# A change to a kernel

A Trainium2 kernel in raw Bass. Each change is traced through the code before it is run; then its result is given, and at the end why.

## The inputs

From the reference program:

~~~python
D_MODEL = 1024
BATCH = 1
SEQ = 256
DEPTH = 1
DEC_BATCH = 8
DEC_SEQ = 4
PAST_LEN = 2048
PAGE_SIZE = 128
A_HEADS = 8
A_HEAD_DIM = 64
A_WIDTH = A_HEADS * A_HEAD_DIM
DILATED = ((128, 1), (512, 4), (2048, 16))
WIN_MAX = max(w for w, _ in DILATED)
QB = 128
POOL_WINDOWS = (2, 4, 8, 16)
POOL_GROUPS = len(POOL_WINDOWS)
B_WIDTH = D_MODEL - A_WIDTH
POOL_GROUP_DIM = B_WIDTH // POOL_GROUPS
POOL_STATE = max(POOL_WINDOWS) - 1
MIX_IN = 3 * A_WIDTH + B_WIDTH
MIX_OUT = A_WIDTH + B_WIDTH
N_MEM = 256
X_HEADS = 4
X_HEAD_DIM = D_MODEL // X_HEADS
X_WIDTH = X_HEADS * X_HEAD_DIM
N_EXPERTS = 32
TOP_K = 4
D_FF = D_MODEL
SWIGLU_LIMIT = 7.0
SWIGLU_ALPHA = 1.702
MOE_BLOCK = 128
N_BUCKETS = 32
REL_MAX_DIST = WIN_MAX
RMS_EPS = 1e-6
NEG = -1e30
kernel_name = 'hybrid_dilated_pool_moe_decode_step'
_drawn_inputs = setup_inputs
def setup_inputs(seed: int = 0) -> dict:
    key = jax.random.key(seed)
    ks = iter(jax.random.split(key, 32))
    def nrm(shape, scale=1.0):
        return jax.random.normal(next(ks), shape, jnp.float32) * scale
    def gain(shape):
        return 1.0 + nrm(shape, 0.05)
    lb = min(WIN_MAX, PAST_LEN)
    return {
        'x_prompt': nrm((BATCH, SEQ, D_MODEL)),
        'x_sample': nrm((DEC_BATCH, DEC_SEQ, D_MODEL)),
        'cache_k_win': nrm((DEPTH, DEC_BATCH, lb, A_HEADS, A_HEAD_DIM)),
        'cache_v_win': nrm((DEPTH, DEC_BATCH, lb, A_HEADS, A_HEAD_DIM)),
        'state_pool': nrm((DEPTH, DEC_BATCH, POOL_STATE, B_WIDTH)),
        'cache_mem_k': nrm((DEPTH, DEC_BATCH, N_MEM, X_HEADS, X_HEAD_DIM)),
        'cache_mem_v': nrm((DEPTH, DEC_BATCH, N_MEM, X_HEADS, X_HEAD_DIM)),
        'mem_prompt': nrm((BATCH, N_MEM, D_MODEL)),
        'rel_bias': nrm((N_BUCKETS, A_HEADS), 0.5),
        'g_mix': gain((DEPTH, D_MODEL)),
        'w_in': nrm((DEPTH, D_MODEL, MIX_IN), D_MODEL ** -0.5),
        'w_pool': nrm((DEPTH, POOL_GROUPS, POOL_GROUP_DIM, POOL_GROUP_DIM), POOL_GROUP_DIM ** -0.5),
        'pool_scale': gain((DEPTH, B_WIDTH)),
        'w_out': nrm((DEPTH, MIX_OUT, D_MODEL), MIX_OUT ** -0.5),
        'g_mem': gain((DEPTH, D_MODEL)),
        'g_x': gain((DEPTH, D_MODEL)),
        'w_xq': nrm((DEPTH, D_MODEL, X_WIDTH), D_MODEL ** -0.5),
        'w_xk': nrm((DEPTH, D_MODEL, X_WIDTH), D_MODEL ** -0.5),
        'w_xv': nrm((DEPTH, D_MODEL, X_WIDTH), D_MODEL ** -0.5),
        'w_xo': nrm((DEPTH, X_WIDTH, D_MODEL), X_WIDTH ** -0.5),
        'g_ff': gain((DEPTH, D_MODEL)),
        'w_router': nrm((DEPTH, D_MODEL, N_EXPERTS), D_MODEL ** -0.5),
        'b_router': nrm((DEPTH, N_EXPERTS), 0.01),
        'w_gate_up': nrm((DEPTH, N_EXPERTS, D_MODEL, 2 * D_FF), D_MODEL ** -0.5),
        'b_gate_up': nrm((DEPTH, N_EXPERTS, 2 * D_FF), 0.01),
        'w_down': nrm((DEPTH, N_EXPERTS, D_FF, D_MODEL), D_FF ** -0.5),
        'b_down': nrm((DEPTH, N_EXPERTS, D_MODEL), 0.01),
        'g_final': gain((D_MODEL,)),
    }
def setup_inputs(seed=0):
    import zlib
    import numpy as np
    out = dict(_drawn_inputs(seed))
    spreads = {}
    factors = {'g_x': 3.142, 'b_gate_up': 8.0, 'b_down': 8.0}
    for name, (base, spread) in spreads.items():
        noise = np.random.default_rng([zlib.crc32(name.encode()), seed]).standard_normal(out[name].shape)
        drawn = base * np.exp(spread * noise) if base else spread * noise
        out[name] = __import__('jax').numpy.asarray(drawn.astype(out[name].dtype))
    for name, factor in factors.items():
        out[name] = (out[name] * factor).astype(out[name].dtype)
    return out
~~~

## The kernel

This version passes the check below. Parts that the changes do not touch are left out, as marked.

~~~python
import math
from contextlib import ExitStack
import concourse.bass as bass
import numpy as np
from concourse import mybir
P = 128
D = 1024
KC = D // P
SEQ, DEC_B, DEC_T = 256, 8, 4
NS = DEC_B * DEC_T
T = SEQ + NS
TOK = [(0, P), (P, P), (SEQ, NS)]
PAST = 2048
HEADS, HD = 8, 64
AW = HEADS * HD
# ... lines 16 to 25 left out
NEG = -1e30
EPS = 1e-6
BUCKETS = 32
TOEP = 384
# ... lines 30 to 41 left out
def constants():
    dist = 255 - np.arange(TOEP)
    count = (dist <= 128).astype(int) + (dist % 4 == 0) + (dist % 16 == 0)
    ok = (dist >= 0) & (count > 0)
    toep = bias_rows(dist, np.where(ok, np.log(np.maximum(count, 1)), NEG))
# ... lines 47 to 55 left out
    qb, qt = np.arange(NS)[None, :] // DEC_T, np.arange(NS)[None, :] % DEC_T
    fresh_mask = np.where((kb == qb) & (kt <= qt), np.where(kt == qt, math.log(3.0), 0.0), NEG)
# ... lines 58 to 67 left out
    return {
        "c_diag": diag,
        "c_xdiag": xdiag,
        "c_bias": np.concatenate([toep] + window + fresh, 1).astype(np.float32),
        "c_fresh": fresh_mask.astype(np.float32),
        "c_first": np.tile(first.reshape(1, 64), (P, 1)).astype(np.float32),
        "c_ident": np.eye(P, dtype=np.float32),
# ... lines 75 to 79 left out
def build(nc, i, o):
# ... lines 81 to 84 left out
    with ctx:
        def sb(name, shape, dt=f32):
            return ctx.enter_context(nc.sbuf_tensor(name, shape, dt))
        def sem(name):
            return ctx.enter_context(nc.semaphore(name))
        toep_dram = nc.dram_tensor("toep_dram", (HEADS, TOEP), f32, kind="Internal").ap()
# ... lines 91 to 100 left out
        ident = sb("ident", [P, P])
# ... lines 102 to 136 left out
        cb = mkTf[0:33, 0:TOEP + 10 * P]
        rb = mkTf[0:33, 1300:1308]
# ... lines 139 to 141 left out
        before = mkTf[:, 256:384]
# ... lines 143 to 148 left out
        toep_sb = att[0:HEADS, 8000:8000 + TOEP]
# ... lines 150 to 152 left out
        bsw = sb("bsw", [P, 3, DEC_T, HEADS])
        bfr = sb("bfr", [NS, DEC_B, DEC_T, HEADS])
        pp = sb("pp", [P, 4, DEC_T, HEADS])
        pr = sb("pr", [P, 4, DEC_T, HEADS])
# ... lines 157 to 211 left out
        bank = [ctx.enter_context(nc.psum_tensor(f"bank{b}", [P, 512], f32)) for b in range(8)]
        sx_bank = bank[7]
        jobs = []
        def add(*name):
            jobs.append(name)
        for t in range(3):
            for h in range(2):
                add("tr1", t, h)
        add("toep")
        for c in range(4):
            add("u", c)
        for c in range(3):
            add("qkv", 0, c)
        add("state"), add("qkv", 2)
        add("utp"), add("uts"), add("trq", 2), add("trk", 2), add("fresh", 0), add("fresh", 1), add("trq", 0), add("trk", 0)
        for c in range(3):
            add("qkv", 1, c)
# ... lines 229 to 235 stand in the diff
        FILL = {(b, lot): [] for b in range(DEC_B) for lot in range(2)}
        for t in range(2):
            for h in range(2):
                FILL[0, t].append(("trm", t, h))
        for n, (t, h) in enumerate([(0, 0), (0, 1), (1, 0), (1, 1)]):
            FILL[1 + n // 2, n % 2].append(("mk", t, h))
            FILL[3, n // 2].append(("trmk", t, h))
            FILL[3 + n, 1].append(("mv", t, h))
        for lot in range(2):
            for f in FILL[0, lot]:
                add(*f)
# ... lines 247 to 255 stand in the diff
                add(*f)
            add("qb", b, 3), add("o", b - 1), add("s", b, 0), add("s", b, 1)
# ... lines 258 to 265 stand in the diff
        add("pvt", DEC_B - 2), add("o", DEC_B - 1), add("out", 0, 0), add("out", 0, 1), add("pv", DEC_B - 1)
        add("out", 1, 0), add("out", 1, 1), add("pvt", DEC_B - 1), add("out", 2)
        for b in range(2):
            for m in range(2):
                add("trck", b, m, 0), add("trck", b, m, 1)
        for t in range(3):
            add("tr2", t, 0), add("tr2", t, 1)
        for c in range(8):
            add("xq", c)
        XUNITS = [(hp, qt) for hp in range(2) for qt in range(2)]
        CROSS = [("keys", 2), ("scores", 1), ("xs", 0), ("keys", 3), ("scores", 2), ("xs", 1), ("xpt", 0), ("keys", 4), ("scores", 3),
                 ("xo_", 0), ("keys", 5), ("scores", 4), ("xs", 2), ("xpt", 1), ("keys", 6), ("scores", 5), ("xo_", 1), ("keys", 7),
                 ("scores", 6), ("xs", 3), ("scores", 7), ("xpt", 2), ("xo_", 2)]
        for kind, n in CROSS:
            if kind == "keys":
                for m in range(2):
                    add("trck", n, m, 0), add("trck", n, m, 1)
            elif kind != "scores":
                add(kind, n)
        add("xpts"), add("xpt", 3), add("xo_", 3)
        for g in range(2):
            for h in range(2):
                add("pvx", g, h)
        for g in range(2):
# ... lines 290 to 296 stand in the diff
        bank_free = [sem(f"bank_free{b}") for b in range(TURN)]
        def place(name):
            n = number[name]
            return n % TURN, n // TURN
        def take(pe, *name):
            b, use = place(name)
            if use:
                pe.wait_ge(bank_free[b], use)
            return bank[b], bank_full[b]
        def product(eng, *name):
            b, use = place(name)
            eng.wait_ge(bank_full[b], use + 1)
            return bank[b], bank_free[b]
        def read_out(eng, *name):
            b, use = place(name)
            eng.wait_ge(bank_free[b], use + 1)
        loaded = {}
        def load(eng, name, out, in_):
            eng.dma_start(out, in_).then_inc(loaded[name], 16)
        for n in ("x0", "x1", "x2", "rel", "cbias", "cfresh", "cfirst", "ident", "before", "iota", "gcol", "wr",
                  "state", "wpool", "pscale", "toep", "mem", "expert", "diag", "xdiag", "braw0", "braw1", "braw2", "brow", "bdn",
# ... lines 318 to 328 left out
        late_k, late_v = sem("late_k"), sem("late_v")
# ... lines 330 to 365 left out
        most_in = sem("most_in")
        stored = {n: sem(f"stored_{n}") for n in ("copies", "kv", "pool", "mk", "mv", "y")}
        dve_done = sem("dve_done")
        act_done = sem("act_done")
        pool_done = sem("pool_done")
        onehot_in, pick_in, xe_in, xg_full, gc_in, uc_in, gu_in, sg_in, a_in, at_full, at_in, y_read = (
            sem(n) for n in ("onehot_in", "pick_in", "xe_in", "xg_full", "gc_in", "uc_in", "gu_in", "sg_in", "a_in", "at_full",
                             "at_in", "y_read"))
        gated_in, back_full, back_in, z_full, z_read = (sem(n) for n in ("gated_in", "back_full", "back_in", "z_full", "z_read"))
        xsum = sem("xsum")
        tall = sem("tall")
        hparts_in = sem("hparts_in")
        scale_in = sem("scale_in")
        rows_in = sem("rows_in")
        early_sum = sem("early_sum")
# ... lines 381 to 386 stand in the diff
        bank_z, bank_x = bank[5:7], bank[7]
        ROUTED = (0, 2, 1)
        BACK = [(0, 0), (2, None), (0, 1), (1, 0), (1, 1)]
        LAST = (2, 0, 1)
        KEEP = PAST - DEC_T
        pieces = []
        for b in range(DEC_B):
            for src, dst in (("cache_k_win", "k_win_sample"), ("cache_v_win", "v_win_sample")):
                for h in range(2):
                    pieces.append(tuple(ap.rearrange("s h d -> (s h d)").rearrange("(c j a n) -> c a j n", c=2, a=16, j=8)[h]
                                        for ap in (o[dst][0, b, 0:KEEP], i[src][0, b, DEC_T:PAST])))
        w_in = i["w_in"][0].rearrange("(k p) n -> k p n", p=P)
        def wch(name):
            return i[name][0].rearrange("(k p) n -> k p n", p=P)
# ... lines 401 to 411 stand in the diff
            load(sp, "gcol", gcol[:, :, :], i["g_all"])
            load(sp, "rel", rb[0:BUCKETS, :], i["rel_bias"])
            load(sp, "cbias", cb[:, 0:TOEP + 6 * P + 4 * NS], i["c_bias"])
            for k in range(KC):
                sp.dma_start(wide[:, k, :], w_in[k]).then_inc(wide_in[k], 16)
            load(sp, "cfresh", fmask[:, :], i["c_fresh"])
            load(sp, "state", state, i["state_pool"][0].rearrange("b s d -> (b s) d"))
            load(sp, "cfirst", bs, i["c_first"])
            load(sp, "wpool", wpool, i["w_pool"][0].rearrange("g c e -> c g e"))
            load(sp, "pscale", pscale[:, :], i["pool_scale_col"])
            load(sp, "iota", iota[:, :], i["c_iota"])
            def copy(n):
                for _ in range(n):
                    dst, src = pieces.pop(0)
                    sp.dma_start(dst, src).then_inc(stored["copies"], 16)
# ... lines 427 to 429 left out
            def slim_round(r):
# ... lines 431 to 434 left out
                for n, k in enumerate(LEAVES if r == 3 else range(KC)):
# ... lines 436 to 453 left out
            load(sp, "mem", hn[:, 0:2, :], i["mem_prompt"][0].rearrange("(p t) d -> p t d", p=P))
            load(sp, "diag", own, i["c_diag"])
            load(sp, "anti", anti, i["c_anti"])
            copy(COPIES.pop(0))
            sp.wait_ge(toep_out, 16)
            sp.wait_ge(squares, 5)
            skew = bass.AP(toep_dram.tensor, 0, [[1, P], [TOEP, HEADS], [1, SEQ]])
            load(sp, "toep", bias, skew)
            slim_first(range(6))
            copy(COPIES.pop(0))
            sp.wait_ge(w_read, 3)
            window(kwin[1], i["cache_k_win"], 1, k_in[1])
            sp.wait_ge(w_read, 5)
            window(kwin[0], i["cache_k_win"], 2, k_in[0])
            sp.wait_ge(w_read, 7)
            window(vwin, i["cache_v_win"], 0, v_in)
            sp.wait_ge(scored, 1)
            slim_first(range(6, KC))
            copy(COPIES.pop(0))
            for b in range(1, DEC_B):
                if 1 < b < DEC_B - 1:
                    sp.wait_ge(scored, b)
# ... lines 476 to 486 stand in the diff
                sp.dma_start(dst, i[name][0, b].rearrange("(p m) h d -> p m (h d)", p=P)).then_inc(s, 16)
            for b in range(4):
                cache_mem(cmem[b], "cache_mem_k", b, ck_in[b])
            copy(COPIES.pop(0))
            slim_round(3)
            bb, use = place(("pvt", DEC_B - 1))
            sp.wait_ge(bank_full[bb], use + 1)
            for b in range(4):
                cache_mem(cmem[4 + b], "cache_mem_v", b, cv_in[b])
            for s in range(3):
                load(sp, f"braw{s}", braw[32 * s:32 * s + 32, :], i["b_gate_up"][0])
            bb, use = place(("tr2", 1, 1))
            sp.wait_ge(bank_full[bb], use + 1)
            load(sp, "xdiag", xown, i["c_xdiag"])
            for b in range(4, DEC_B):
# ... lines 502 to 504 left out
                if b == 5:
                    copy(COPIES.pop(0))
# ... lines 507 to 511 left out
            copy(COPIES.pop(0))
            b, use = place(("xo_", 3))
            sp.wait_ge(bank_full[b], use + 1)
            load(sp, "before", before, i["c_before"])
            load(sp, "wr", wr, i["w_router"][0].rearrange("(p k) n -> p k n", k=KC))
            copy(COPIES.pop(0))
            b, use = place(("pvxt", 1))
            sp.wait_ge(bank_full[b], use + 1)
            load(sp, "bdn", bdn, i["b_down"][0])
            load(sp, "brow", brow, bass.AP(i["b_router"].tensor, 0, [[0, P], [1, EXPERTS]]))
            load(sp, "expert", expert1, i["c_expert"])
            sp.wait_ge(stored["mv"], 16)
            load(sp, "gfin", gfin, i["g_final_rows"])
# ... lines 525 to 530 left out
            def step0():
# ... lines 532 to 534 left out
                copy(COPIES.pop(0))
# ... lines 536 to 546 left out
            copy(len(pieces))
# ... lines 548 to 555 left out
            for c, t in enumerate(LAST):
# ... lines 557 to 563 left out
        def _(pool):
# ... lines 565 to 576 left out
            read_out(pool, "toep")
# ... lines 578 to 636 left out
                    pool.wait_ge(bf_in, 2 * part + h + 1)
                    src = hn[:, 1, c] if part == 0 else rest[:, c]
                    nc.gpsimd.tensor_tensor(rest[:, c], src, hparts[1][:, part, c], ALU.subtract).then_inc(left_in, 1)
            pool.wait_ge(left_in, 4)
            pool.wait_ge(stored["kv"], 64)
            pool.wait_ge(stored["pool"], 48)
            pool.wait_ge(stored["mk"], 16)
            pool.wait_ge(stored["mv"], 16)
        @block.scalar
        def _(act):
            A = nc.scalar.activation
            step = [0]
            def link(ins):
                step[0] += 1
                ins.then_inc(act_done, 1)
                act.wait_ge(act_done, step[0])
# ... lines 653 to 660 stand in the diff
                n = TOK[t][1]
                act.wait_ge(loaded[f"x{t}"], 16)
                root(t, n, x[0:n, t, :], hn[0:n, t, :])
            def rows_out(t):
                for c in range(3):
                    ps, s = product(act, "qkv", t, c)
                    A(qkvn[:, c, t, :], ps[:, :], ACT.Copy, scale=stat[:, 28 + t:29 + t] if c == 0 else stat[:, t:t + 1]).then_inc(s, 1)
            ps, s = product(act, "toep")
            A(toep_sb, ps[0:HEADS, 0:TOEP], ACT.Copy).then_inc(s, 1)
            act.wait_ge(loaded["mem"], 16)
            for t in range(2):
                root(3 + t, P, hn[:, t, :], att[:, 9024:10048])
            act.wait_ge(rooted, 1)
            rows_out(0)
            ps, s = product(act, "state")
# ... lines 676 to 680 left out
            def late_keys(b):
                act.wait_ge(k_in[b % 2], 64 * (b // 2 + 1))
                if b:
                    late_rows(kwin[b % 2][:, 8, :], kwin[b % 2], late_k)
                else:
                    late_rows(late_first, near_first, late_k)
            def late_values(b):
                act.wait_ge(v_in, 64 * (b + 1))
                late_rows(vwin[:, 8, :], vwin, late_v)
# ... lines 690 to 717 left out
            def unit_pt(u):
                w = 2 * P * (UNITS[u][1] + 1)
                ps, s = product(act, "pt", u)
# ... lines 721 to 725 left out
            def fill(name):
                kind, t, h = name
                ps, s = product(act, *name)
                if kind == "trm":
# ... lines 730 to 733 left out
                elif kind == "mk":
                    A(hn[:, t, 512 * h:512 * h + 512], ps[:, :], ACT.Copy, scale=stat[:, 3 + t:4 + t]).then_inc(s, 1)
                elif kind == "trmk":
# ... lines 737 to 777 left out
            for t, (t0, n) in enumerate(TOK):
# ... lines 779 to 807 left out
            for kind, n in CROSS:
                if kind == "keys":
                    act.wait_ge(xs_part, n - 1)
                    keys_in(n)
                elif kind == "xs":
                    prompt_exp(n)
                elif kind == "xpt":
# ... lines 815 to 818 left out
                elif kind == "xo_":
# ... lines 820 to 833 left out
            read_out(act, "xo", 0, 0), read_out(act, "xo", 0, 1)
            root(16, P, x[:, 0, :], hn[:, 0, :])
            read_out(act, "xo", 2)
# ... lines 837 to 845 left out
            read_out(act, "xo", 1, 1)
            A(hn[:, 1, 512:D], x[:, 1, 512:D], ACT.Square, accum_out=meansq[:, 17:18]).then_inc(early_sum, 1)
            read_out(act, "xo", 1, 0)
# ... lines 849 to 862 left out
            for t, (t0, n) in enumerate(TOK):
# ... lines 864 to 890 left out
            for c, t in enumerate(LAST):
# ... lines 892 to 895 left out
        def _(dve):
# ... lines 897 to 902 left out
            def inverse_root(col, n, count):
                dve.wait_ge(squares, count)
# ... lines 905 to 911 left out
            def norm(col, n, src, dst, count):
                inverse_root(col, n, count)
# ... lines 914 to 924 left out
            V.memset(rb[32:33, :], 1.0).then_inc(rb_rep, 1)
# ... lines 926 to 928 left out
            for t in range(2):
# ... lines 930 to 933 left out
                ins = V.tensor_scalar(rdiag[:, t, :], ident[:, :], stat[:, t:t + 1], None, ALU.mult)
# ... lines 935 to 937 left out
            V.tensor_copy(bsw[:, 0:2, :, :], sx_bank[:, 256:272].rearrange("p (k h) -> p k h", h=HEADS).unsqueeze(2).broadcast_to([P, 2, DEC_T, HEADS]))
            V.tensor_copy(bsw[:, 2, :, :], sx_bank[:, 272:304].rearrange("p (t h) -> p t h", h=HEADS))
            dve.wait_ge(loaded["cfresh"], 16)
            for b in range(DEC_B):
                ins = V.tensor_tensor(bfr[:, b, :, :], sx_bank[0:NS, 304:336].rearrange("p (t h) -> p t h", h=HEADS),
                                      fmask[:, 4 * b:4 * b + 4].unsqueeze(2).broadcast_to([NS, DEC_T, HEADS]), ALU.add)
# ... lines 944 to 954 left out
            for g, w in enumerate(POOLW):
# ... lines 956 to 971 left out
            for c in range(3):
                V.tensor_copy(rowsel[NS * c:NS * c + NS, :], ident[NS * c:NS * c + NS, NS * c:NS * c + NS])
# ... lines 974 to 980 left out
            def logits(u):
                hp, qt = UNITS[u]
                nk = P * (qt + 1)
                if u >= 2:
                    b_, use = place(("pt", u - 2))
# ... lines 986 to 1009 left out
            def shares(b):
                dve.wait_ge(zall, b + 1)
                link(V.reciprocal(zz, zz))
                V.tensor_tensor(pr[:, :, :, :].rearrange("p k t h -> p k (t h)"), pr[:, :, :, :].rearrange("p k t h -> p k (t h)"),
                                zz.unsqueeze(1).broadcast_to([P, 4, 32]), ALU.mult).then_inc(prob, 1)
            def keep(b):
                if b:
                    b_, use = place(("pvt", b - 1))
                    dve.wait_ge(bank_full[b_], use + 1)
                else:
                    dve.wait_ge(loaded["diag"], 16)
                ps, s = product(dve, "pv", b)
                V.tensor_tensor(kept, ps[:, :], own[:, 0:AW], ALU.mult).then_inc(s, 1)
            def row(b, t):
                kw, pd = kwin[b % 2], prod if b else prod_first
                ps, s = product(dve, "qb", b, t)
# ... lines 1026 to 1039 stand in the diff
            def largest_score(b):
                s = S_[b % 2]
                link(V.tensor_tensor(s, s, bsw[:, :, :, :], ALU.add))
                link(V.tensor_reduce(mx, s.rearrange("p k t h -> p (t h) k"), AX.X, ALU.max))
                V.tensor_tensor(mx[0:NS, :], mx[0:NS, :], bfr[:, b, :, :].rearrange("p t h -> p (t h)"), ALU.max).then_inc(scored, 1)
            for h in range(2):
                ps, s = product(dve, "fresh", h)
                dst = bfr[:, :, :, :].rearrange("p b t (c h) -> p h c (b t)", h=2)[:, h]
                V.tensor_tensor(dst, dst, ps[0:NS, 0:128].rearrange("p (c q) -> p c q", q=NS), ALU.add).then_inc(s, 1)
            for t in range(2):
# ... lines 1050 to 1055 stand in the diff
                read_out(dve, "fresh", h)
            largest_score(0)
# ... lines 1058 to 1063 stand in the diff
                if b > 1:
# ... lines 1065 to 1070 stand in the diff
                        dve.wait_ge(expd, 2)
                        share(0, 1, P)
                    if t < 3:
                        (shift, sums, shares)[t](b - 1)
                    if b >= 2 and t == 0:
                        keep(b - 2)
                    if t == 2:
                        logits(b)
                largest_score(b)
            dve.wait_ge(expd, 2 * DEC_B)
            share(DEC_B - 1, DEC_B, P * (UNITS[DEC_B - 1][1] + 1))
            shift(DEC_B - 1), keep(DEC_B - 2), sums(DEC_B - 1), shares(DEC_B - 1)
            for u in range(2):
                b_, use = place(("s", DEC_B - 1, u))
                dve.wait_ge(bank_full[b_], use + 1)
            link(V.memset(qm, 0.0))
# ... lines 1087 to 1103 left out
            for t, (t0, n) in enumerate(TOK):
# ... lines 1105 to 1130 left out
            for kind, n in CROSS:
                if kind == "keys":
                    dve.wait_ge(xs_part, n - 1)
                    keys_in(n)
                elif kind == "xs":
                    xmax(n)
                elif kind == "xpt" and n < 2:
# ... lines 1138 to 1151 left out
            def largest(t):
                n = TOK[t][1]
                ps, s = product(dve, "route", t)
                V.scalar_tensor_tensor(out=logit[0:n, t, :], in0=ps[0:n, 0:EXPERTS], scalar=stat[0:n, 16 + t:17 + t], in1=brow[0:n, :],
                                       op0=ALU.mult, op1=ALU.add).then_inc(s, 1)
                read_out(dve, "route", t)
# ... lines 1158 to 1163 left out
            def slots(t):
                n = TOK[t][1]
                ps, s = product(dve, "pos", t)
                V.tensor_copy(posn[0:n, t, :], ps[0:n, 0:EXPERTS]).then_inc(s, 1)
                read_out(dve, "pos", t)
# ... lines 1169 to 1173 left out
            def scale_of(t, n, count):
                inverse_root(16 + t, n, count)
                dve.sem_inc(scale_in, 1)
            def gained_half(h):
                for kh in range(2):
                    ps, s = product(dve, "tr3", 1, h, kh)
# ... lines 1180 to 1191 left out
            residual("xo", 0)
            scale_of(0, P, 9)
            residual("xo", 2)
            gained("tr3", tb, gff, (0,))
            scale_of(2, NS, 10)
            residual("xo", 1, (1,))
# ... lines 1198 to 1201 left out
            gained("tr3", tb, gff, (2,))
            largest(2)
            gained_half(1)
            residual("xo", 1, (0,))
# ... lines 1206 to 1224 left out
            ps, s = product(dve, "count")
# ... lines 1226 to 1239 left out
            for t, (t0, n) in enumerate(TOK):
                link(V.tensor_scalar(stat[0:n, 20 + t:21 + t], top[0:n, t, 0:1], -1.0, None, ALU.mult))
            dve.sem_inc(toph, 1)
            for t, n in enumerate(MROWS):
# ... lines 1244 to 1248 left out
            for t, (t0, n) in enumerate(TOK):
# ... lines 1250 to 1271 left out
            def step_(n, e, i, pair):
                if i % 2:
                    for t, (t0, m) in enumerate(TOK):
# ... lines 1275 to 1311 left out
            for c, t in enumerate(LAST):
# ... lines 1313 to 1317 left out
        def _(pe):
            M = nc.tensor.matmul
            TR = nc.tensor.transpose
            def transposes(name, count, tiles=(0, 1, 2)):
                for t in tiles:
                    t0, n = TOK[t]
                    pe.wait_ge(normed, count + t)
                    for h in range(2):
                        ps, s = take(pe, name, t, h)
                        for c in range(4):
                            ins = TR(ps[:, P * c:P * c + n], hn[0:n, t, 512 * h + P * c:512 * h + P * c + P], ident[0:n, 0:n])
                        ins.then_inc(s, 1)
            pe.wait_ge(loaded["ident"], 16)
            for t, (t0, n) in enumerate(TOK):
                if t < 2:
                    pe.wait_ge(loaded[f"x{t}"], 16)
                else:
                    pe.wait_ge(normed, 1)
                for h in range(2):
                    ps, s = take(pe, "tr1", t, h)
                    for c in range(4):
                        cols = slice(512 * h + P * c, 512 * h + P * c + P)
                        ins = TR(ps[:, P * c:P * c + n], x[0:n, t, cols] if t < 2 else hn[0:n, t, cols], ident[0:n, 0:n])
                    ins.then_inc(s, 1)
# ... lines 1342 to 1355 stand in the diff
            tk = [take(pe, "qkv", 0, c) for c in range(3)]
            for k in range(KC):
                pe.wait_ge(wide_in[k], 16)
                for c in range(4):
                    ins = M(tu[c][0][:, 0:T], wide[:, k, 1536 + P * c:1536 + P * c + P], ta[:, k, :], start=k == 0, stop=k == KC - 1)
                    if k == KC - 1:
                        ins.then_inc(tu[c][1], 1)
                for c in range(3):
                    ins = M(tk[c][0][:, :], ta[:, k, 0:P], wide[:, k, 512 * c:512 * c + 512], start=k == 0, stop=k == KC - 1)
                    if k == KC - 1:
                        ins.then_inc(tk[c][1], 1)
                if k == 0:
                    pe.wait_ge(rdiag_in, 1)
                    for t in range(2):
                        ins = M(sx_bank[:, P * t:P * t + P], ones[:, :], rdiag[:, t, :], start=True, stop=True)
# ... lines 1371 to 1374 left out
            for c in range(4):
                ins = TR(ps[:, ns * c:ns * c + ns], state[:, P * c:P * c + P], ident[0:ns, 0:ns])
# ... lines 1377 to 1385 left out
            for c in range(4):
                ins = TR(ps[0:STATE, P * c:P * c + P], uP[:, c, UP - STATE:UP], ident[:, :])
            ins.then_inc(s, 1)
            ps, s = take(pe, "uts")
            for c in range(4):
                ins = TR(ps[0:NS, P * c:P * c + P], unew[:, c, :], ident[:, :])
            ins.then_inc(s, 1)
            def turn_rows(t):
                t0, n = TOK[t]
                for ci, name, src in ((0, "trq", qn), (1, "trk", kn)):
                    read_out(pe, *(("qkv", t, ci) if t < 2 else ("qkv", 2)))
                    ps, s = take(pe, name, t)
                    for c in range(4):
                        if name == "trq" and t < 2:
                            ins = M(ps[:, P * c:P * c + n], src[0:n, t, P * c:P * c + P], anti, start=True, stop=True)
                        else:
                            ins = TR(ps[:, P * c:P * c + n], src[0:n, t, P * c:P * c + P], ident[0:n, 0:n])
# ... lines 1403 to 1412 left out
            def row(b, t):
                ps, s = take(pe, "qb", b, t)
                r = DEC_T * b + t
                M(ps[:, :], rowsel[:, r:r + 1].broadcast_to([96, P]), qparts, start=True, stop=True).then_inc(s, 1)
            ROWS_AT = {0: (0, 1), 2: (2,), 3: (3,)}
            tk = [take(pe, "qkv", 1, c) for c in range(3)]
            for k in range(KC):
# ... lines 1420 to 1425 left out
                for t in ROWS_AT.get(k, ()):
                    pe.wait_ge(qparts_in, 1)
                    row(0, t)
            row(1, 0), row(1, 1)
# ... lines 1430 to 1440 left out
            def turned(u):
                hp, qt = UNITS[u]
                pe.wait_ge(scaled, u + 1)
                ps, s = take(pe, "pt", u)
# ... lines 1445 to 1449 left out
            def unit_values(u):
                hp, qt = UNITS[u]
                read_out(pe, "pt", u)
# ... lines 1453 to 1484 left out
            def fill(name):
                kind, t, h = name
                if kind == "trm":
                    ps, s = take(pe, *name)
                    for c in range(4):
                        ins = TR(ps[:, P * c:P * c + P], hn[:, t, 512 * h + P * c:512 * h + P * c + P], ident[:, :])
                    ins.then_inc(s, 1)
                elif kind in ("mk", "mv"):
                    if h == 0:
                        read_out(pe, "trm", t, 0), read_out(pe, "trm", t, 1)
                    ps, s = take(pe, *name)
                    for k in range(KC):
                        if t == 0 and h == 0:
                            pe.wait_ge(slim_in[k], 16 if kind == "mk" else 32)
                        ins = M(ps[:, :], ta[:, k, P * t:P * t + P], slim[:, k, 512 * h:512 * h + 512], start=k == 0, stop=k == KC - 1)
                    ins.then_inc(s, 1)
                else:
                    read_out(pe, "mk", t, h)
                    ps, s = take(pe, *name)
                    for c in range(4):
                        ins = TR(ps[:, P * c:P * c + P], hn[:, t, 512 * h + P * c:512 * h + P * c + P], ident[:, :])
                    ins.then_inc(s, 1)
# ... lines 1507 to 1517 stand in the diff
                            ins = M(ps[g, :], flat[0:NS, 3, :], vn[0:NS, 2, :], start=False, stop=True, tile_position=(0, 32 * t))
                        else:
                            ins = M(ps[g, :], flat[:, kind, :], vwin[:, 8 if kind == 2 else 4 * kind + t, :], start=k == 0, stop=False)
                ins.then_inc(s, 1)
            def turn_values(b):
                read_out(pe, "pv", b)
                ps, s = take(pe, "pvt", b)
                for c in range(4):
                    ins = M(ps[:, 4 * c:4 * c + 4], kept[:, P * c:P * c + P], own[:, AW:AW + DEC_T], start=True, stop=True)
                ins.then_inc(s, 1)
            for lot in range(2):
                for f in FILL[0, lot]:
                    fill(f)
            pe.wait_ge(loaded["wpool"], 16)
            for g in range(4):
                pe.wait_ge(pooled, g + 1)
# ... lines 1534 to 1541 stand in the diff
                for f in FILL[b, 0]:
                    fill(f)
                row(b, 3)
                unit_values(b - 1)
                scores(b)
# ... lines 1547 to 1554 stand in the diff
            turn_values(DEC_B - 2)
            unit_values(DEC_B - 1)
            round_[0] = 3
            read_out(pe, "o", DEC_B - 1)
            rows_times("out", 0, tb, P, 0)
            values(DEC_B - 1)
            rows_times("out", 1, tb, P, P)
            turn_values(DEC_B - 1)
            read_out(pe, "pvt", DEC_B - 1)
            rows_times("out", 2, tb, NS, SEQ)
            def turn_keys(b):
                pe.wait_ge(ck_in[b % 4], 16 * (b // 4 + 1))
                for m in range(2):
                    for h in range(2):
                        ps, s = take(pe, "trck", b, m, h)
                        for c in range(4):
                            ins = TR(ps[:, P * c:P * c + P], cmem[b % 4][:, m, 512 * h + P * c:512 * h + P * c + P], ident[:, :])
# ... lines 1572 to 1600 left out
            def xturned(u):
                pe.wait_ge(scaled, 9 + u)
                ps, s = take(pe, "xpt", u)
                for h in range(2):
                    for c in range(2):
                        z = P * (2 * h + c)
                        ins = TR(ps[:, z:z + P], lg[u % 2][:, h, P * c:P * c + P], ident[:, :])
# ... lines 1608 to 1621 left out
            for kind, n in CROSS:
                if kind == "keys":
                    turn_keys(n)
                elif kind == "scores":
                    cross_scores(n)
                elif kind == "xs":
                    xscores(n)
                elif kind == "xpt":
# ... lines 1630 to 1634 left out
            for m in range(2):
                ins = TR(ps[:, P * m:P * m + P], px[:, P * m:P * m + P], ident[:, :])
# ... lines 1637 to 1665 left out
            def turned_rows(t):
                t0, n = TOK[t]
                src = x[0:n, t, :].rearrange("n (p k) -> n k p", k=KC)
                for h in range(2):
                    ps, s = take(pe, "tr3", t, h)
                    for c in range(4):
                        ins = TR(ps[:, P * c:P * c + n], src[:, 4 * h + c, :], ident[0:n, 0:n])
                    ins.then_inc(s, 1)
            def turned_half(h):
                src = x[:, 1, :].rearrange("n (p k) -> n k p", k=KC)
                for kh in range(2):
                    ps, s = take(pe, "tr3", 1, h, kh)
                    for c in range(4):
                        rows = src[:, 4 * kh + c, 64 * h:64 * h + 64]
                        out = ps[64 * h:64 * h + 64, P * c:P * c + P]
                        ins = M(out, rows, ident[:, :], start=True, stop=True) if h else TR(out, rows, ident[:, :])
                    ins.then_inc(s, 1)
            def route(t):
                t0, n = TOK[t]
                read_out(pe, "tr3", t, 0), read_out(pe, "tr3", t, 1)
                ps, s = take(pe, "route", t)
                for k in range(KC):
                    ins = M(ps[0:n, 0:EXPERTS], tb[:, k, t0:t0 + n], wr[:, k, :], start=k == 0, stop=k == KC - 1)
# ... lines 1689 to 1699 stand in the diff
                    ins = M(tk[0][:, :], ta[:, k, P:2 * P], slim[:, k, 512 * h:512 * h + 512], start=k == 0, stop=k == KC - 1)
                    if k == KC - 1:
                        ins.then_inc(tk[1], 1)
                    elif h == 0:
                        ins.then_inc(slim_used, 1)
            def position(t):
                n = TOK[t][1]
                at = ROUTED.index(t)
                pe.wait_ge(hots, at + 1)
                ps, s = take(pe, "pos", t)
                for t_ in ROUTED[:at]:
                    m = TOK[t_][1]
                    M(ps[0:n, 0:EXPERTS], ones[0:m, 0:n], msk[0:m, t_, :], start=t_ == 0, stop=False)
                M(ps[0:n, 0:EXPERTS], before[0:n, 0:n], msk[0:n, t, :], start=at == 0, stop=True).then_inc(s, 1)
            rows_times("xo", 0, ta, P, 0)
            rows_times("xo", 2, ta, NS, SEQ)
            read_out(pe, "xo", 0, 0), read_out(pe, "xo", 0, 1)
            turned_rows(0)
            tile1 = {1: take(pe, "xo", 1, 1)}
            half_times(1, range(KC))
            pe.wait_ge(loaded["wr"], 16)
            route(0)
            read_out(pe, "xo", 2)
            turned_rows(2)
            tile1[0] = take(pe, "xo", 1, 0)
            half_times(0, range(KC // 2))
            route(2)
            read_out(pe, "xo", 1, 1)
            turned_half(1)
            pe.wait_ge(loaded["before"], 16)
            position(0)
            half_times(0, range(KC // 2, KC))
# ... lines 1732 to 1742 stand in the diff
            for t, (t0, n) in enumerate(TOK):
                ins = M(ps[0:1, 0:EXPERTS], ones[0:n, 0:1], msk[0:n, t, :], start=t == 0, stop=t == 2)
            ins.then_inc(s, 1)
            def gather(n, half, bk=bank_x):
                for k in range(4 * half, 4 * half + 4):
                    c = 2 * CAP * (k % 4)
                    for t in range(2):
                        for s in range(3):
                            M(bk[:, c:c + 2 * CAP], hparts[t][:, s, P * k:P * k + P], onehot[:, t, :], start=t == 0 and s == 0, stop=False)
                    ins = M(bk[:, c:c + 2 * CAP], hparts2[:, P * k:P * k + P], onehot[0:96, 2, :], start=False, stop=True)
                ins.then_inc(xg_full, 1)
            pe.wait_ge(hparts_in, 1)
            pe.wait_ge(onehot_in, 2)
            pe.wait_ge(bf_in, 5)
            gather(0, 0)
# ... lines 1758 to 1781 left out
            def step_(n, i, pair, first=False):
                buf = 1 - i // 2
                pe.wait_ge(pick_in, n + 1)
                for q, bk in enumerate((bank_g, bank_u)):
# ... lines 1786 to 1790 left out
                for k in range(KC):
# ... lines 1792 to 1795 left out
                    for q, bk in enumerate((bank_g, bank_u)):
# ... lines 1797 to 1800 left out
                    if k == 1 and i == 0 and first:
                        pe.wait_ge(gmats, 3)
                        for t, (t0, m) in enumerate(TOK):
                            ins = TR(bank_b[0:EXPERTS, t0:t0 + m], gmat[0:m, t, :], ident[0:m, 0:m])
# ... lines 1805 to 1807 left out
                if i % 2:
                    pe.wait_ge(gated_in, pair + 1)
                    for t, (t0, m) in enumerate(TOK):
                        ins = TR(bank_b[:, t0:t0 + m], gated[0:m, t, :], ident[0:m, 0:m])
# ... lines 1812 to 1817 left out
                for j in range(4):
                    ins = TR(bank_t[:, P * j:P * j + P], act_[:, P * j:P * j + P], ident[:, :])
# ... lines 1820 to 1846 left out
_OUTS = [
    ("y_prompt", (1, SEQ, D)), ("y_sample", (DEC_B, DEC_T, D)),
    ("k_win_prompt", (1, 1, SEQ, HEADS, HD)), ("v_win_prompt", (1, 1, SEQ, HEADS, HD)),
    ("pool_prompt", (1, 1, STATE, AW)),
    ("mem_k_prompt", (1, 1, NMEM, XH, XHD)), ("mem_v_prompt", (1, 1, NMEM, XH, XHD)),
    ("k_win_sample", (1, DEC_B, PAST, HEADS, HD)), ("v_win_sample", (1, DEC_B, PAST, HEADS, HD)),
    ("pool_sample", (1, DEC_B, STATE, AW)),
]
_PLAIN = ["x_prompt", "x_sample", "cache_k_win", "cache_v_win", "state_pool", "cache_mem_k", "cache_mem_v",
          "mem_prompt", "rel_bias", "w_in", "w_pool", "w_out", "w_xq", "w_xk", "w_xv", "w_xo", "w_router",
          "b_router", "w_gate_up", "b_gate_up", "w_down", "b_down"]
def kernel(**inputs):
# ... lines 1859 to 1869 left out
    ins = {n: nc.dram_tensor(f"in_{n}", a.shape, _mybir.dt.from_np(a.dtype), kind="ExternalInput").ap() for n, a in arrays.items()}
    outs = {n: nc.dram_tensor(f"out_{n}", shape, _mybir.dt.float32, kind="ExternalOutput").ap() for n, shape in _OUTS}
# ... lines 1872 to 1874 left out
~~~

## The check

Each version is built for the chip and then run in the instruction-level simulator with its race detector on. The run must end, and the outputs must be finite and agree with the reference within bounds. A version can fail by a data race, a semaphore race, a deadlock, NaN or inf, wrong values, a read of memory that it has not written, or a refusal by the build. The simulator fills memory that was never written with NaN and refuses most reads of bytes that still belong to an earlier tile.

## Change 1, to the kernel above

~~~diff
--- before.py
+++ after.py
@@ -229,7 +229,7 @@
         for t in range(DEC_T):
             add("qb", 0, t)
         add("qb", 1, 0), add("qb", 1, 1), add("trq", 1), add("trk", 1)
-        COPIES = [4, 1, 3, 1, 2, 2, 2, 2, 2, 2, 3, 2, 2, 2]
+        COPIES = [5, 1, 3, 1, 2, 2, 2, 2, 2, 2, 3, 2, 1, 3]
         ROUND_AT = {3: 1, 7: 2}
         UNITS = [(hp, qt) for hp in range(4) for qt in range(2)]
         add("s", 0, 0), add("s", 0, 1)
@@ -247,9 +247,7 @@
         for g in range(4):
             add("pool", g)
         for b in range(1, DEC_B):
-            if b == 1:
-                add("qb", b, 2)
-            add("pt", b - 1)
+            add("qb", b, 2), add("pt", b - 1)
             if b >= 2:
                 add("pvt", b - 2)
             for f in FILL[b, 0]:
@@ -258,8 +256,6 @@
             if b + 1 < DEC_B:
                 add("qb", b + 1, 0), add("qb", b + 1, 1)
             add("pv", b - 1)
-            if b + 1 < DEC_B:
-                add("qb", b + 1, 2)
             for f in FILL[b, 1]:
                 add(*f)
         add("pt", DEC_B - 1)
@@ -290,7 +286,7 @@
             add("pvxt", g)
         add("xo", 0, 0), add("xo", 0, 1), add("xo", 2), add("tr3", 0, 0), add("tr3", 0, 1), add("xo", 1, 1), add("route", 0)
         add("tr3", 2, 0), add("tr3", 2, 1), add("xo", 1, 0), add("route", 2), add("tr3", 1, 1, 0), add("tr3", 1, 1, 1), add("pos", 0)
-        add("route", 1), add("pos", 2), add("tr3", 1, 0, 0), add("tr3", 1, 0, 1), add("pos", 1), add("count")
+        add("tr3", 1, 0, 0), add("tr3", 1, 0, 1), add("route", 1), add("pos", 2), add("pos", 1), add("count")
         number = {name: n for n, name in enumerate(jobs)}
         assert len(number) == len(jobs)
         bank_full = [sem(f"bank_full{b}") for b in range(TURN)]
@@ -381,6 +377,7 @@
         early_root = sem("early_root")
         bf_in = sem("bf_in")
         left_in = sem("left_in")
+        upper_in = sem("upper_in")
         gt_full, gt_in = sem("gt_full"), sem("gt_in")
         fin = sem("fin")
         bank_g, bank_u, bank_t, bank_b, bank_y = bank[0:5]
@@ -401,11 +398,11 @@
         SLIM = ["w_xk", "w_xv", "w_out", "w_xq", "w_xo"]
         LEAVES = [0, 4, 1, 5, 2, 6, 3, 7]
         SLIM_LAST = [("mk", 1, 1), ("mv", 1, 1), ("out", 2), ("xq", 7), None]
-        ident_rows, second_rows = i["c_ident"], i["x_prompt"][0, P:2 * P, :]
         block = ctx.enter_context(nc.Block())
         @block.sync
         def _(sp):
-            for t in (0, 2):
+            load(sp, "ident", ident[:, :], i["c_ident"])
+            for t in (0, 2, 1):
                 t0, n = TOK[t]
                 src = i["x_prompt"][0, t0:t0 + n, :] if t < 2 else i["x_sample"].rearrange("b t d -> (b t) d")
                 load(sp, f"x{t}", x[0:n, t, :], src)
@@ -476,11 +473,11 @@
                     window(kwin[(b + 1) % 2], i["cache_k_win"], b + 1, k_in[(b + 1) % 2])
                 if b in ROUND_AT:
                     slim_round(ROUND_AT[b])
+                else:
+                    copy(COPIES.pop(0))
                 bb, use = place(("pv", b - 1))
                 sp.wait_ge(bank_full[bb], use + 1)
                 window(vwin, i["cache_v_win"], b, v_in)
-                if b not in ROUND_AT:
-                    copy(COPIES.pop(0))
             copy(COPIES.pop(0))
             sp.wait_ge(scored, DEC_B)
             def cache_mem(dst, name, b, s):
@@ -653,8 +650,6 @@
             def root(col, n, src, junk, wait_eps=False):
                 link(A(junk, src, ACT.Square, accum_out=meansq[0:n, col:col + 1]))
                 A(stat[0:n, col:col + 1], meansq[0:n, col:col + 1], ACT.Sqrt, bias=eps[0:n, :], scale=1.0 / D).then_inc(squares, 1)
-            load(act, "ident", ident[:, :], ident_rows)
-            load(act, "x1", x[:, 1, :], second_rows)
             act.wait_ge(consts, 2)
             link(A(stat[:, 35:36], eps[:, :], ACT.Sqrt))
             for t in (2, 0, 1):
@@ -1026,14 +1021,10 @@
                 if b:
                     pair = kw[:, 0:8, :].rearrange("p (k s) n -> p k s n", k=2)[:, :, t, :]
                     V.tensor_tensor(pd[:, 0:2, :], pair, ps[:, :].unsqueeze(1).broadcast_to([P, 2, AW]), ALU.mult)
-                    if t == 0:
-                        dve.wait_ge(late_k, b + 1)
                     V.tensor_tensor(pd[:, 2, :], kw[:, 8, :], ps[:, :], ALU.mult).then_inc(s, 1)
                 else:
                     V.tensor_tensor(pd[:, 0, :], near_first[:, t, :], ps[:, :], ALU.mult)
                     V.tensor_tensor(pd[:, 1, :], far_first[:, t, :], ps[:, :], ALU.mult)
-                    if t == 0:
-                        dve.wait_ge(late_k, 1)
                     V.tensor_tensor(pd[:, 2, :], late_first, ps[:, :], ALU.mult).then_inc(s, 1)
                 read_out(dve, "qb", b, t)
                 link(V.tensor_reduce(S_[b % 2][:, :, t, :], pd.rearrange("p k (h d) -> p k h d", d=HD), AX.X, ALU.add))
@@ -1050,6 +1041,7 @@
                 inverse_root(3 + t, P, 4 + t)
             dve.sem_inc(rooted, 1)
             dve.wait_ge(k_in[0], 64)
+            dve.wait_ge(late_k, 1)
             for t in range(DEC_T):
                 row(0, t)
             for h in range(2):
@@ -1058,6 +1050,7 @@
             dve.wait_ge(loaded["toep"], 16)
             dve.wait_ge(stored["pool"], 48)
             dve.wait_ge(k_in[1], 64)
+            dve.wait_ge(late_k, 2)
             row(1, 0), shift(0)
             logits(0)
             for b in range(1, DEC_B):
@@ -1065,6 +1058,7 @@
                     dve.wait_ge(expd, 2 * b)
                     share(b - 1, b, P * (UNITS[b - 1][1] + 1))
                 dve.wait_ge(k_in[b % 2], 64 * (b // 2 + 1))
+                dve.wait_ge(late_k, b + 1)
                 for t in range(0 if b > 1 else 1, DEC_T):
                     row(b, t)
                     if b == 1 and t == 1:
@@ -1342,14 +1336,14 @@
             pe.wait_ge(loaded["cbias"], 16)
             pe.wait_ge(loaded["rel"], 16)
             pe.wait_ge(rb_rep, 1)
-            ps, s = take(pe, "toep")
-            M(ps[0:HEADS, 0:TOEP], rb, cb[:, 0:TOEP], start=True, stop=True).then_inc(s, 1)
             for kind in range(6):
                 c = TOEP + P * kind
                 M(sx_bank[:, 256 + 8 * kind:264 + 8 * kind], cb[:, c:c + P], rb, start=True, stop=True)
             for t in range(DEC_T):
                 c = TOEP + 6 * P + NS * t
                 M(sx_bank[0:NS, 304 + 8 * t:312 + 8 * t], cb[:, c:c + NS], rb, start=True, stop=True)
+            ps, s = take(pe, "toep")
+            M(ps[0:HEADS, 0:TOEP], rb, cb[:, 0:TOEP], start=True, stop=True).then_inc(s, 1)
             for t in range(3):
                 read_out(pe, "tr1", t, 0), read_out(pe, "tr1", t, 1)
             tu = [take(pe, "u", c) for c in range(4)]
@@ -1507,11 +1501,10 @@
             def values(b):
                 pe.wait_ge(prob, b + 1)
                 pe.wait_ge(v_in, 64 * (b + 1))
+                pe.wait_ge(late_v, b + 1)
                 ps, s = take(pe, "pv", b)
                 flat = pr[:, :, :, :].rearrange("p k t h -> p k (t h)")
-                for k, kind in enumerate((0, 1, 2, 3)):
-                    if kind == 2:
-                        pe.wait_ge(late_v, b + 1)
+                for k, kind in enumerate((2, 0, 1, 3)):
                     for t in range(DEC_T):
                         g = slice(32 * t, 32 * t + 32)
                         if kind == 3:
@@ -1534,8 +1527,7 @@
                 ps, s = take(pe, "pool", g)
                 M(ps[:, 0:T], wpool[:, g, :], dT[:, g, :], start=True, stop=True).then_inc(s, 1)
             for b in range(1, DEC_B):
-                if b == 1:
-                    row(b, 2)
+                row(b, 2)
                 turned(b - 1)
                 if b >= 2:
                     turn_values(b - 2)
@@ -1547,8 +1539,6 @@
                 if b + 1 < DEC_B:
                     row(b + 1, 0), row(b + 1, 1)
                 values(b - 1)
-                if b + 1 < DEC_B:
-                    row(b + 1, 2)
                 for f in FILL[b, 1]:
                     fill(f)
             turned(DEC_B - 1)
@@ -1689,11 +1679,12 @@
                 ins.then_inc(s, 1)
             def route_half(h):
                 read_out(pe, "tr3", 1, h, 0), read_out(pe, "tr3", 1, h, 1)
+                if h == 0:
+                    pe.wait_ge(upper_in, 1)
                 for k in range(KC):
                     ins = M(route1[0][:, 0:EXPERTS], tb[64 * h:64 * h + 64, k, P:2 * P], wr[64 * h:64 * h + 64, k, :],
                             start=h == 1 and k == 0, stop=h == 0 and k == KC - 1)
-                if h == 0:
-                    ins.then_inc(route1[1], 1)
+                ins.then_inc(route1[1] if h == 0 else upper_in, 1)
             def half_times(h, ks):
                 tk = tile1[h]
                 for k in ks:
@@ -1732,11 +1723,11 @@
             b_, use = place(("xo", 1, 0))
             pe.wait_ge(bank_full[b_], use + 1)
             pe.sem_inc(slim_used, 1)
+            read_out(pe, "xo", 1, 0)
+            turned_half(0)
             route1 = take(pe, "route", 1)
             route_half(1)
             position(2)
-            read_out(pe, "xo", 1, 0)
-            turned_half(0)
             route_half(0)
             position(1)
             ps, s = take(pe, "count")
~~~

### Trace

1. The hunks, in order.
- H1: `COPIES` gets new counts; touches `pieces`, `stored["copies"]`.
- H2, H3: job `("qb", b, 2)` moves from after `("pv", b-2)` to the head of trip b; bank numbers shift.
- H4: jobs `("tr3",1,0,*)` move ahead of `("route",1)`, `("pos",2)`.
- H5: new semaphore `upper_in`.
- H6: `ident` and `x1` are now loaded on SP.
- H7: `copy` moves ahead of the `pv` wait and the `vwin` load.
- H8: the two ACT loads go.
- H9 to H12: the `late_k` waits leave `row` and stand before the row loops on DVE.
- H13: the `toep` matmul moves behind ten matmuls into `sx_bank[:, 256:336]`.
- H14: `late_v` wait hoisted; accumulation order (2, 0, 1, 3).
- H15, H16: PE order of `row(b, 2)` follows H2, H3.
- H17: `route_half(1)` increments `upper_in`, `route_half(0)` waits on it.
- H18: `turned_half(0)` moves ahead of `take(pe, "route", 1)`.

2. H1, H7, copies. `pieces` holds 8 × 2 × 2 = 32. The old list sums to 30, the new one 5+1+3+1+2×6+3+2+1+3 = 31, both 14 entries. `copy(len(pieces))` sends the last piece. The number of pops is unchanged: five trips (b = 1, 2, 4, 5, 6) pop as before. The copies read cache rows `DEC_T:PAST` and write output rows `0:KEEP` in DRAM, with no on-chip buffer, so their place on the queue orders nothing else. The total on `stored["copies"]` stays 512.

3. H6, H8, loads. `loaded["ident"]` and `loaded["x1"]` each still get one increment of 16. PE has `pe.wait_ge(loaded["ident"], 16)` and `pe.wait_ge(loaded[f"x{t}"], 16)`; ACT has `act.wait_ge(loaded[f"x{t}"], 16)` inside `for t in (2, 0, 1)`. For t = 1, `TOK[1] = (128, 128)` gives `x_prompt[0, 128:256, :]`, the old `second_rows`. Both removed names have no other printed use. The removed ACT block held no wait.

4. H13, does the `toep` count still cover what it covered? ACT reads the bank after `product(act, "toep")`. The increment sits on the matmul itself, and `take` still precedes it. The job list keeps `toep` as job 6, after six `tr1` jobs. DVE reads `sx_bank[:, 256:336]` for `bsw` and `bfr`; its wait stands in lines 935 to 937, left out. On PE the next printed increment after `k == 0` follows the `rdiag` matmuls into the same bank, later than all ten writes in both versions. The Trainium skill, "PSUM — Partial Sum Buffer", states that matmuls start and complete in program order, so any later increment on a PE matmul still covers the ten writes. They now finish earlier than `toep`, which only strengthens the order. Each has `start=True, stop=True` on its own columns, so no sum is lost to cleared bits.

5. H2, H3, H15, H16, job order against PE order. New trip b: jobs qb(b,2), pt(b-1), pvt(b-2), fills, qb(b,3), o(b-1), s, s, qb(b+1,0), qb(b+1,1), pv(b-1), fills. PE: `row(b, 2)`, `turned(b-1)`, `turn_values(b-2)`, fills, `row(b, 3)`, `unit_values`, `scores`, `row(b+1,0)`, `row(b+1,1)`, `values(b-1)`, fills. They match for b = 1, b = 4 and b = 7, where qb(7,2) is added once at the head. The net move is qb(b,2) past `FILL[b-1, 1]`, which holds 2, 1, 3, 1, 1, 1 jobs for b-1 = 1… corrected by hand: lot 1 holds mk at trips 1 and 2, two trmk plus mv at trip 3, one mv at trips 4 to 6.

6. Can that move close a cycle? DVE reads qb(b,2) at `row(b, 2)`, after `keep(b-2)` and `shift`, `sums` of b-1. PE must first pass the fills, read out by ACT. At trip 3: trmk(1,0), trmk(1,1) wait `read_out(pe, "mk", 1, h)`, placed in trip 2; mv(0,0) waits on `slim_in[k]` reaching 32, loaded by `slim_round(1)` at SP trip b = 3, after `wait_ge(scored, 3)` and the last mk job. `scored` = 3 needs `largest_score(2)` only, which needs qb(2,3), issued long before. At trip 6, mv(1,1) needs no new load. Each fill's `take` waits for the job `TURN` places earlier, one place further back than before. `TURN` and ACT's placing of `fill` are left out. The printed lines show no fill that waits on DVE's `row(b, 2)` or later.

7. H9 to H12, `late_k`. ACT's `late_keys(b)` waits `k_in[b % 2]`, then writes row 8 and signals `late_k`; the values 1, 2, b+1 match the old ones. The hoist passes only two multiplies with no increment, and in `row` the `product(dve, "qb", b, t)` wait. For b = 0, `late_k` ≥ 1 precedes `row(0, 0)`; for b = 1, ≥ 2 precedes `row(1, 0)`; for b = 7, ≥ 8 follows `k_in[1]` ≥ 256. DVE increments nothing between the new and old positions, so ACT cannot depend on the skipped stretch. The reads of `kw[:, 8, :]` and `late_first` stay behind the wait.

8. H14, accumulation. k = 0 is now kind 2 with `start=k == 0`: for t = 0..3 it writes quadrant `32t:32t+32` from `vwin[:, 8, :]`. Kinds 0 and 1 follow with `start` false, kind 3 closes. Each quadrant gets exactly one starting matmul, first. The same PSUM page says groups in different quadrants of one bank are independent. `late_v` ≥ b+1 now precedes the first read of row 8; only `take` lies between new and old wait, which signals nothing. Only the fp32 summation order changes.

9. H4, H18, tail order. Jobs: pos0, tr3(1,0,0), tr3(1,0,1), route1, pos2, pos1, count. PE: `position(0)`, `turned_half(0)`, take route1, `position(2)`, `position(1)`, count: the same. `turned_half(0)` follows `read_out(pe, "xo", 1, 0)`, freed by DVE's `residual("xo", 1, (0,))`, which follows `largest(2)` and `gained_half(1)`; PE issued route(2) and `turned_half(1)` earlier, so this is met. Does DVE need pos2 before reading tr3(1,0,*)? PE still issues `position(2)` before `route_half(0)`, the first place that waits on those reads. In between, take route1 and take pos2 wait for jobs `TURN` back: for `TURN` = 7, xo(1,0) and route2, both already read. `position(2)` needs `hots` ≥ 2, from tile 2's route. DVE lines 1206 to 1224 are left out; either order of `slots(2)` and `gained_half(0)` is served.

10. H17, two row tiles in one bank. `route_half(1)` uses partitions 64:128, `route_half(0)` partitions 0:64, both into `route1[0][:, 0:32]`. The PSUM page warns that different row tiles writing one bank at once collide and need software ordering. Previously `turned_half(0)` and its read-out lay between them; that read-out no longer implies half 1 has finished. The new line `pe.wait_ge(upper_in, 1)` supplies it: one increment, on the last matmul of half 1, one wait for 1. The `position(2)` group between uses another bank, since take pos2 is the next job number, so route1's bits survive. `route1[1]` is still incremented once.

11. Weighing. No printed line yields a race, a count mismatch or a cycle. The riskiest new access is `route_half(0)` accumulating onto half 1's partial sum, closed by `pe.wait_ge(upper_in, 1)`. The residual risk is a cycle from the shifted banks through unprinted ACT and DVE order. The forecast is a pass.

Verdict before the run: it passes the check (chance of passing: 80 in 100).

### Result

The version passed the check.

## Why change 1 passed

A near version failed with a data race:

~~~text
PsumBankConflict: PSUM bank conflict (core 0): PE WRITE(bank5) and the earlier PE WRITE(bank5) both use PSUM bank 5, partitions 0-31, and nothing orders them: the earlier instruction is PE instruction #1088 and engine PE is only synchronized with PE instructions through #1080. PSUM collision: two Tensor Engine matmuls from different row tiles (stationary operands at SBUF partitions 64 and 0, tiling mode 64x128) write the same PSUM bank quadrant (partitions 0-127 and 0-127) without ordering. The PE array runs different row tiles of one tiling mode concurrently; on trn2 this is NRT error 1004 (PSUM_COLLISION) at 4 or more fp32 columns per matmul and silently wrong sums at 1-2 columns.
[cut]
~~~

From that version to this one:

~~~diff
--- before.py
+++ after.py
@@ -378,4 +378,5 @@
         bf_in = sem("bf_in")
         left_in = sem("left_in")
+        upper_in = sem("upper_in")
         gt_full, gt_in = sem("gt_full"), sem("gt_in")
         fin = sem("fin")
@@ -1679,9 +1680,10 @@
             def route_half(h):
                 read_out(pe, "tr3", 1, h, 0), read_out(pe, "tr3", 1, h, 1)
+                if h == 0:
+                    pe.wait_ge(upper_in, 1)
                 for k in range(KC):
                     ins = M(route1[0][:, 0:EXPERTS], tb[64 * h:64 * h + 64, k, P:2 * P], wr[64 * h:64 * h + 64, k, :],
                             start=h == 1 and k == 0, stop=h == 0 and k == KC - 1)
-                if h == 0:
-                    ins.then_inc(route1[1], 1)
+                ins.then_inc(route1[1] if h == 0 else upper_in, 1)
             def half_times(h, ks):
                 tk = tile1[h]
~~~

The weak place is `route_half`: both halves accumulate into `route1[0][:, 0:EXPERTS]` from different row tiles, with stationary operands `tb[64 * h:64 * h + 64, ...]` at partitions 64 and 0. The deciding rule comes from the Trainium skill, "PSUM — Partial Sum Buffer", and the message agrees: two matmuls from different row tiles may not write one bank at once, and software must order them.

Before the change, `turned_half(0)` was issued between the halves. The `read_out(pe, "tr3", 1, h, 0)` at the head of `route_half(0)` waited for DVE's read of a product signalled after half 1, so it ordered the halves. With `turned_half(0)` moved ahead of `route_half(1)`, that wait covers only earlier matmuls.

The near version lacks `pe.wait_ge(upper_in, 1)` and the increment on half 1's last matmul. Its message names tiles at partitions 64 and 0 in bank 5, with PE synchronized through #1080 and the earlier write at #1088. The gap of 8 equals `KC`, so these are likely the end of `turned_half(0)` and the last matmul of half 1. By the skill page, such an overlap at the 32 columns written here raises error 1004 on trn2.

This version increments `upper_in` once, on that matmul, and half 0 waits for 1. No chip run is shown.

The trace in hindsight. Step 10 decided it: it found the ordering lost by moving `turned_half(0)` and closed it with `pe.wait_ge(upper_in, 1)`.

Step 5 first wrote "2, 1, 3, 1, 1, 1"; the counts are 1, 1, 3, 1, 1, 1, as its own correction implies. Step 7's "passes only two multiplies" holds for b = 0; for b ≥ 1 it is one. Step 8's "only `take` lies between new and old wait" is false: the old `late_v` wait stood at `kind == 2`, so the eight matmuls of kinds 0 and 1 also came before it; none of them carries an increment, so the conclusion stands.

Step 4 rested on DVE's left-out wait for `sx_bank`, step 6 on left-out `slim_round` lines and ACT's `fill` order, step 7 on `late_rows`, step 9 on a guessed `TURN` = 7 and left-out DVE lines. The result settles, for the simulator, the doubt about a cycle from the shifted banks.

To carry over. When PE work is moved out from between two matmul groups of different row tiles that write one PSUM bank, check whether a wait on the moved work was what ordered them. Where both groups are of one tiling mode and write the same bank quadrant, the later group needs an explicit drain before it or a wait that is met only after the earlier group's last matmul completes.
